# Conditioned transformer block with two feed-forward layers, retention and attention branches

A Trainium2 kernel in Tile, and a series of changes to it. Each change is traced through the code, then its result is given.

The kernel runs 256 tokens, in two halves of 128, through a modulated feed-forward layer, a mixer with retention and attention branches, a second feed-forward layer and a final norm. Most projections split weights and activations into high and low F32R parts, and `products` adds three matmuls per block into PSUM tiles, most of them of the pool `psa`. `down_product` handles a projection back to `x_sb`: its last four blocks run under `tc.manual_schedule`, the first token half is finished ahead of the second, and the `tail` matmuls for the second half are handed to `after`, which also does the norm that follows. Pools with fixed buffer counts (`slots` 4, `asp` 2, `back` 4, `raws` 4, `psa` 4) hold the operands and sums, and Tile orders every reuse of a buffer behind the last reader of the tile that had it.

## The inputs

The reference program's inputs, by name, type and shape:

~~~text
x: float32 [1, 256, 2048]
c: float32 [1, 2048]
w_ada: float32 [1, 2048, 18432]
b_ada: float32 [1, 18432]
norm_ffn1: float32 [1, 2048]
w_ffn1_gu: float32 [1, 2048, 11264]
w_ffn1_down: float32 [1, 5632, 2048]
norm_mix: float32 [1, 2048]
w_in: float32 [1, 2048, 13312]
w_ret_branch: float32 [1, 2048, 2048]
w_swa_branch: float32 [1, 2048, 2048]
w_out: float32 [1, 2048, 2048]
sinks: float32 [1, 32]
norm_ffn2: float32 [1, 2048]
w_ffn2_gu: float32 [1, 2048, 11264]
w_ffn2_down: float32 [1, 5632, 2048]
norm_final: float32 [2048]
~~~

## The kernel

This version passes the check below. Parts that the changes do not touch are left out, as marked.

~~~python
from contextlib import ExitStack
import numpy as np
import concourse.bass as bass
import concourse.tile as tile
from concourse import mybir
from concourse._compat import with_exitstack
F32 = mybir.dt.float32
F32R = mybir.dt.float32r
U16 = mybir.dt.uint16
AF = mybir.ActivationFunctionType
ALU = mybir.AluOpType
AX = mybir.AxisListType
PSUM = bass.MemoryType.PSUM
P = 128
S = 256
D = 2048
DFF = 5632
NT = S // P
KD = D // P
KF = DFF // P
CH = 512
KB = 4
EPS = 1e-6
RAWS = 4
EARLY = 8
RH, RDK, RDV = 8, 128, 256
QH, KVH, HD = 32, 8, 64
O_RQ, O_RK, O_RV, O_RG = 0, 1024, 2048, 4096
O_SQ, O_SK, O_SV, O_GR, O_GS = 6144, 8192, 8704, 9216, 11264
C_ID = 0
C_COS = C_ID + P
C_SIN = C_COS + NT * 64
C_MASK = C_SIN + NT * 64
C_DEC = C_MASK + 3 * P
C_END = C_DEC + RH * 2 * P
# ... lines 36 to 89 left out
):
# ... lines 91 to 93 left out
    one = ctx.enter_context(tc.tile_pool(name="one", bufs=1))
    raws = ctx.enter_context(tc.tile_pool(name="raws", bufs=RAWS))
    wsp = ctx.enter_context(tc.tile_pool(name="wsp", bufs=3))
    asp = ctx.enter_context(tc.tile_pool(name="asp", bufs=2))
    slots = ctx.enter_context(tc.tile_pool(name="slots", bufs=4))
    tmp = ctx.enter_context(tc.tile_pool(name="tmp", bufs=5))
    flat = ctx.enter_context(tc.tile_pool(name="flat", bufs=3))
    back = ctx.enter_context(tc.tile_pool(name="back", bufs=4))
    two = ctx.enter_context(tc.tile_pool(name="two", bufs=2))
    psa = ctx.enter_context(tc.tile_pool(name="psa", bufs=4, space=PSUM))
    psm = ctx.enter_context(tc.tile_pool(name="psm", bufs=2, space=PSUM))
    psd = ctx.enter_context(tc.tile_pool(name="psd", bufs=2, space=PSUM))
    HALF = -0.5
    uid = [0]
    def nm(s):
        uid[0] += 1
        return f"{s}_{uid[0]}"
    def acc_bank():
        return psa.tile([P, CH], F32, tag="acc", name=nm("pa"))
    def bank():
        return psm.tile([P, CH], F32, tag="ps", name=nm("ps"))
    def side_bank():
        return psd.tile([P, CH], F32, tag="pd", name=nm("pd"))
    def t512():
        return tmp.tile([P, CH], F32, tag="t512", name=nm("t"))
    def a512():
        return t512()
    def slot():
        return slots.tile([P, KD * S], F32, tag="slot", name=nm("slot"))
    def small(n, tag):
        return two.tile([P, n], F32, tag=tag, name=nm(tag))
    small_c = one.tile([P, C_DEC], F32, tag="small_c", name="small_c")
    ident = small_c[:, C_ID : C_ID + P]
    c_row = one.tile([P, D], F32, tag="row", name="c_row")[0:1, :]
# ... lines 128 to 130 left out
    def small_loads():
        nc.scalar.dma_start(ident, consts[:, C_ID : C_ID + P])
        nc.scalar.dma_start(rows[:, P : 2 * P], b_rows[:P])
        nc.scalar.dma_start(rows[:KD, :P], norm_ffn1[0].rearrange("(k p) -> k p", p=P))
        for i, src in enumerate((norm_mix, norm_ffn2)):
            nc.gpsimd.dma_start(
                rows[i * KD : (i + 1) * KD, 3 * P :], src[0].rearrange("(k p) -> k p", p=P)
            )
        nc.gpsimd.dma_start(rows[: 9 * KD - P, 2 * P : 3 * P], b_rows[P:])
    x_sb = one.tile([P, NT, D], F32, tag="x", name="x_sb")
    eps = one.tile([P, 1], F32, tag="eps", name="eps")
# ... lines 142 to 144 left out
    sink_b = one.tile([P, QH], F32, tag="sink", name="sink_b")
    cact = one.tile([P, D], F32, tag="cact", name="cact")
    def spread(j):
        pt = acc_bank()
        nc.tensor.matmul(pt, ones, c_row[:, j * CH : (j + 1) * CH], start=True, stop=True)
        nc.scalar.activation(cact[:, j * CH : (j + 1) * CH], pt, AF.Silu)
    gains = one.tile([P, 3, KD], F32, tag="gains", name="gains")
    bcols = one.tile([P, 9, KD], F32, tag="bcols", name="bcols")
    all_b = bcols.rearrange("p m k -> p (m k)")
    def columns_first():
        pt = bank()
        nc.tensor.transpose(pt[:, :KD], rows[:KD, :P], ident[:KD, :KD])
        nc.tensor.transpose(pt[:, P : 2 * P], rows[:, P : 2 * P], ident)
        nc.scalar.mul(gains[:, 0, :], pt[:, :KD], HALF)
        nc.scalar.copy(all_b[:, :P], pt[:, P : 2 * P])
    def columns_rest():
        pt = bank()
        n, at = 2 * KD, 9 * KD - P
        with tc.issue_after(newest[-1]):
            nc.tensor.transpose(pt[:, :n], rows[:n, 3 * P :], ident[:n, :n])
            nc.tensor.transpose(
                pt[:, P : P + at], rows[:at, 2 * P : 3 * P], ident[:at, :at]
            )
        nc.vector.tensor_copy(gains[:, 1:, :].rearrange("p g k -> p (g k)"), pt[:, :n])
        nc.vector.tensor_copy(all_b[:, P:], pt[:, P : P + at])
        for m in (4, 7):
            nc.vector.tensor_scalar_add(bcols[:, m, :], bcols[:, m, :], 1.0)
    modc = one.tile([P, 9, KD], F32, tag="modc", name="modc")
    AQ = 4
    def ada_load(m, k, w, loads=1):
        src = w_ada[(m * KD + k) * P : (m * KD + k + 1) * P, :]
        for i in range(loads):
            at = slice(i * D // loads, (i + 1) * D // loads)
            nc.sync.dma_start(w[:, at], src[:, at])
# ... lines 179 to 190 left out
    def ada_sums():
        return two.tile([P, KD, AQ], F32, tag="sums", name=nm("sums"))
# ... lines 193 to 203 left out
    def raw_row():
        raw = raws.tile([P, KB, CH], F32, tag="raw", name=nm("raw"))
        return raw.rearrange("p k n -> p (k n)")
    def two_rows(both=None):
        both = slot() if both is None else both
        turn = [both[:, :D], both[:, D:]]
        def place():
            turn.append(turn.pop(0))
            return turn[-1]
        return place
# ... lines 214 to 236 left out
    def gate_out(m, row):
        ps = bank()
        nc.tensor.transpose(ps[:KD, :P], modc[:, m, :], ident)
        flat = t512()[:KD, :P]
        nc.scalar.mul(flat, ps[:KD, :P], row)
        nc.gpsimd.dma_start(gate_d[m // 3].rearrange("(k p) -> k p", p=P), flat)
    def gate_row():
        return one.tile([P, D], F32, tag="row", name=nm("row"))
    gate_d = [tc.dram_tile([D], F32, name=f"gate_d{i}") for i in range(3)]
    def gate_load(row, m):
        return nc.gpsimd.dma_start(row, gate_d[m // 3][None, :].broadcast_to([P, D]))
    pace = {"steps": iter(()), "rate": 0.0, "due": 0.0, "behind": None}
    def set_pace(outputs, halves, place, ahead):
        assert next(pace["steps"], None) is None
        pace["steps"] = conditioning(outputs, place, pace["behind"])
        pace["rate"] = len(outputs) * KD * AQ / halves
        pace["due"] = 0.0
        pace["ahead"] = ahead
    def tick():
        pace["due"] += pace["rate"]
        while pace["due"] >= 1.0:
            pace["due"] -= 1.0
            next(pace["steps"], None)
    turns = []
    def turn_step():
        for one_turn in list(turns):
            if next(one_turn, turns) is turns:
                turns.remove(one_turn)
    def soon(one_turn):
        next(one_turn)
        turns.append(one_turn)
    side = []
    def step():
        while side:
            try:
                next(side[0])
                break
            except StopIteration:
                side.pop(0)
    def load(w, kb, c0):
        raw = raws.tile([P, KB, CH], F32, tag="raw", name=nm("raw"))
        nc.sync.dma_start(raw, w[c0 // CH, :, kb * KB : (kb + 1) * KB, :])
        return raw
    def products(banks, ah, al, wh, wl, starts, ends, halves=range(NT)):
        n = ah.shape[1]
        for j in range(n):
            first, last = starts and j == 0, ends and j == n - 1
            for t in halves:
                ts = slice(t * P, (t + 1) * P)
                ps = banks[t]
                nc.tensor.matmul(ps, ah[:, j, ts], wh[:, j, :], start=first, stop=False)
                nc.tensor.matmul(ps, al[:, j, ts], wh[:, j, :], start=False, stop=False)
                newest.append(
                    nc.tensor.matmul(
                        ps, ah[:, j, ts], wl[:, j, :], start=False, stop=last
                    ).ins
                )
                del newest[:-1]
    def split(pool, tag, src, n, hi_engine="act"):
        k = src.shape[1]
        hi = pool.tile([P, 2, n], F32R, tag=tag + "h", name=nm(tag + "h"))[:, :k, :]
        lo = pool.tile([P, 2, n], F32R, tag=tag + "l", name=nm(tag + "l"))[:, :k, :]
        cast.append(nc.scalar.copy(hi, src).ins)
        del cast[:-1]
        low.append(nc.vector.tensor_sub(lo, src, hi.bitcast(F32)).ins)
        del low[:-1]
        return hi, lo
    cast, low, newest = [], [], []
    def pair_tile():
        return asp.tile([P, 2, CH], F32, tag="a", name=nm("a"))
    class Held:
        def __init__(self):
            self.hi = one.tile([P, KD, S], F32R, tag="hh", name=nm("hh"))
            self.lo = one.tile([P, KD, S], F32R, tag="hl", name=nm("hl"))
        def pair(self, k2):
            return self.hi[:, 2 * k2 : 2 * k2 + 2, :], self.lo[:, 2 * k2 : 2 * k2 + 2, :]
    class Whole:
        def __init__(self, tiles):
            self.tiles = tiles
        def pair(self, k2, home=None):
            t = self.tiles[k2 * 2 // KD]
            j = (2 * k2) % KD
            v = t.rearrange("p (k s) -> p k s", s=S)[:, j : j + 2, :]
            if home is None:
                both = pair_tile()
                home = [both[:, i].bitcast(F32R) for i in range(2)]
            hi, lo = (one_half.rearrange("p (k s) -> p k s", k=2) for one_half in home)
            nc.scalar.copy(hi, v)
            nc.vector.tensor_sub(lo, v, hi.bitcast(F32))
            return hi, lo
    class Kept(Whole):
        def __init__(self, tiles, home):
            super().__init__(tiles)
            self.home = home.rearrange("p i (h n) -> p (i h) n", h=2)
            self.made = {}
        def pair(self, k2, home=None):
            if k2 < 4:
                return super().pair(k2, home)
            if k2 not in self.made:
                both = self.home[:, k2 - 4, :].rearrange("p (i n) -> p i n", i=2)
                self.made[k2] = super().pair(k2, [both[:, i] for i in range(2)])
            return self.made[k2]
    def gemm_part(act, w, col0s, banks, kb, KT, ahead=None, close=None):
        pairs = [act.pair(kb * 2 + h) for h in range(2)]
        for i, c0 in enumerate(col0s):
            raw = None if ahead else load(w, kb, c0)
            for h in range(2):
                if ahead:
                    wh, wl = ahead[h]
                else:
                    wh, wl = split(wsp, "w", raw[:, 2 * h : 2 * h + 2, :], CH)
                ah, al = pairs[h]
                ends = kb * KB + 2 * h + 2 == KT or (i == close and h == 1)
                products(banks[i], ah, al, wh, wl, kb + h == 0, ends)
                tick()
            turn_step()
    def gemm(act, w, col0s, KT=KD, ahead=None):
        banks = [[acc_bank() for _ in range(NT)] for _ in col0s]
        for kb in range(KT // KB):
            gemm_part(act, w, col0s, banks, kb, KT, None if kb else ahead)
            step()
        return banks
    def home_tile():
        return slots.tile([P, 2, KD * P], F32R, tag="slot", name=nm("home"))
    def views_of(home):
        return [home[:, i].rearrange("p (k n) -> p k n", n=CH) for i in range(2)]
    def home_views():
        return views_of(home_tile())
    def at_first_use(make):
        made = []
        def get():
            if not made:
                made.append(make())
            return made[0]
        return get
    def weight(w, kb, c0, home=None):
        raw = load(w, kb, c0)
        def part(h):
            src = raw[:, 2 * h : 2 * h + 2, :]
            if home is None:
                return split(wsp, "w", src, CH)
            hi, lo = (home[i][:, 2 * h : 2 * h + 2, :] for i in range(2))
            nc.scalar.copy(hi, src)
            nc.vector.tensor_sub(lo, src, hi.bitcast(F32))
            return hi, lo
        return part
    def weight_by_parts(w, kb, c0, home=None):
        raw = load(w, kb, c0)
        made = {}
        def high(h):
            if home is None:
                made[h] = [
                    wsp.tile([P, 2, CH], F32R, tag=tag, name=nm(tag)) for tag in ("wh", "wl")
                ]
            else:
                views = home()
                made[h] = [view[:, 2 * h : 2 * h + 2, :] for view in views]
            nc.scalar.copy(made[h][0], raw[:, 2 * h : 2 * h + 2, :])
        def low(h):
            hi, lo = made[h]
            pace["behind"] = nc.vector.tensor_sub(
                lo, raw[:, 2 * h : 2 * h + 2, :], hi.bitcast(F32)
            )
        return high, low, made
    def transpose_to(dest, src_of, n, ps=None):
        ps = ps or bank()
        for j in range(n):
            nc.tensor.transpose(ps[:, j * P : (j + 1) * P], src_of(j), ident)
        nc.any.tensor_copy(dest, ps[:, : n * P])
    def words(t):
        return t.bitcast(U16).rearrange("p (n i) -> p n i", i=2)
    def turn_by_dma(dest, src, pool=flat, tag="flat"):
        held = {}
        def apart():
            planes = pool.tile([P, CH], F32, tag=tag, name=nm("flat"))
            planes = planes.bitcast(U16).rearrange("p (i n) -> p i n", i=2)
            with tc.issue_after(cast[-1]):
                for i in range(2):
                    nc.scalar.copy(planes[:, i, :], words(src)[:, :, i])
            held["planes"] = planes
        def turn():
            turned = back.tile([P, 2, KB, P], U16, tag="back", name=nm("back"))
            nc.sync.dma_start_transpose(
                turned.rearrange("p i k n -> p (i k) n"),
                held["planes"].rearrange("p i n -> p (i n)"),
            )
            held["turned"] = turned
        into = dest.bitcast(U16).rearrange("p k (s i) -> p k s i", i=2)
        def together():
            with tc.issue_after(cast[-1]):
                for i in range(2):
                    nc.scalar.copy(into[:, :, :, i], held["turned"][:, i])
        return apart, turn, together
    def rsqrt(v, n):
        r = small(n, f"rs{n}")
        q = small(n, f"rq{n}")
        nc.scalar.activation(r, v, AF.Sqrt)
        nc.vector.reciprocal(r, r)
# ... lines 435 to 441 left out
    def flat_tile():
        return flat.tile([P, CH], F32, tag="flat", name=nm("flat"))
    def square_sum(dest, src, unread=side_bank):
        nc.scalar.activation(unread(), src, AF.Square, accum_out=dest)
    def root_table():
        nc.scalar.activation(small(1, "root"), eps, AF.Abs_reciprocal_sqrt)
    def mean_of_three(ssq, t):
        b = small(1, "base")
        nc.vector.tensor_reduce(
            out=b, in_=ssq[:, t * 4 : t * 4 + 3], axis=AX.X, op=ALU.add
        )
        nc.vector.tensor_scalar(
            out=b, in0=b, scalar1=1.0 / D, scalar2=EPS, op0=ALU.mult, op1=ALU.add
        )
        return b
    class Root:
        def __init__(self, ssq, t):
            self.base = mean_of_three(ssq, t)
            self.last = ssq[:, t * 4 + 3 : t * 4 + 4]
            self.r, self.v, self.q = (small(1, tag) for tag in ("rs1", "var", "rq1"))
        def root(self):
            nc.scalar.activation(
                self.r, self.last, AF.Abs_reciprocal_sqrt, bias=self.base, scale=1.0 / D
            )
        def mean(self):
            nc.vector.tensor_scalar(
                out=self.v, in0=self.last, scalar1=1.0 / D, scalar2=self.base,
                op0=ALU.mult, op1=ALU.add,
            )
        def near(self):
            nc.vector.scalar_tensor_tensor(
                out=self.q, in0=self.v, scalar=self.r, in1=self.r, op0=ALU.mult, op1=ALU.mult
            )
        def nearer(self):
            nc.vector.scalar_tensor_tensor(
                out=self.r, in0=self.q, scalar=-3.0, in1=self.r, op0=ALU.add, op1=ALU.mult
            )
        def all(self):
            for piece in (self.root, self.mean, self.near, self.nearer):
                piece()
            return self.r
    def modulated(h, k, src, m_shift):
        nc.scalar.activation(
            h, src, AF.Identity,
            bias=modc[:, m_shift, k : k + 1], scale=modc[:, m_shift + 1, k : k + 1],
        )
    def parts_of_h(held, k, h):
        h = h.rearrange("p (k s) -> p k s", s=S)
        nc.scalar.copy(held.hi[:, k : k + 2, :], h)
        nc.vector.tensor_sub(held.lo[:, k : k + 2, :], h, held.hi[:, k : k + 2, :].bitcast(F32))
    def add_gated(bank, t, c0, gate, ssq):
        y = t512()
        xs = x_sb[:, t, c0 : c0 + CH]
        nc.vector.tensor_mul(y, bank, gate[:, c0 : c0 + CH])
        nc.vector.tensor_add(xs, xs, y)
        if ssq is None:
            return
        ci = c0 // CH
        square_sum(ssq[:, t * 4 + ci : t * 4 + ci + 1], xs)
    def later(work, then=None, quick=False):
        (a0, t0, m0), (a1, t1, m1) = work
        order = [a0, a1, None, None, None, t0, t1, None, m0]
        for f in order[:7] + order[7 + quick :]:
            yield
            if f is not None:
                f()
        m1()
        if then is not None:
            then()
    def later_by_pairs(work):
        for apart, _, _ in work:
            apart()
        for _ in range(5):
            yield
        for a in range(0, len(work), 2):
            for which in (1, 2):
                yield
                for parts in work[a : a + 2]:
                    parts[which]()
    def later_by_three(work):
        (a0, t0, m0), (a1, t1, m1), (a2, t2, m2), (a3, t3, m3) = work
        yield
        for fs in (
            (a0,), (a1,), (a2,), (), (t0, t1), (t2,), (a3,), (m0,), (m1,), (m2,), (), (t3,),
            (), (m3,),
        ):
            for f in fs:
                f()
            yield
    def later_at_once(work):
        for which, steps in enumerate((4, 1, 0)):
            for parts in work:
                parts[which]()
            for _ in range(steps):
                yield
    def swiglu_up(banks_g, banks_u, tiles, ci, parts=None, by_dma=False):
        k0 = ci * KB
        dest = tiles[k0 // KD].rearrange("p (k s) -> p k s", s=S)
        kk = k0 % KD
        work = []
        for t in range(NT):
            s = t512()
            g, u = banks_g[t], banks_u[t]
            if parts is not None:
                nc.vector.tensor_add(s, g, parts[0][t])
                nc.vector.tensor_add(parts[1][t], u, parts[1][t])
# ... lines 548 to 550 left out
            if by_dma:
                work.append(turn_by_dma(dest[:, kk : kk + KB, t * P : (t + 1) * P], s))
                continue
            transpose_to(
                dest[:, kk : kk + KB, t * P : (t + 1) * P],
                lambda j: s[:, j * P : (j + 1) * P],
                KB,
            )
        if work:
            turns.append(later(work))
    def ffn_up(held, w, tiles, first, bg=None, turned=(), ahead=None):
        for ci in range(first, DFF // CH):
            bg = bg or gemm(held, w, [ci * CH])[0]
            bu = gemm(held, w, [DFF + ci * CH], ahead=ahead)[0]
            swiglu_up(bg, bu, tiles, ci, by_dma=ci in turned)
            bg = ahead = None
    ORDERED = {mybir.EngineType.PE, mybir.EngineType.DVE, mybir.EngineType.Activation}
    def spare_of(held):
        return [
            t[:, KD // 2 :, :].rearrange("p (k a) s -> p k (a s)", a=2)
            for t in (held.hi, held.lo)
        ]
    def down_product(act, w, gate, KT, spare, before, after, parted=False):
        ssq = small(NT * 4, "ssq")
        banks = gemm(act, w, [0, CH], KT=KT)
        for i in range(2):
            for t in range(NT):
                add_gated(banks[i][t], t, i * CH, gate, ssq)
        c0s = [2 * CH, 3 * CH]
        banks = [[acc_bank() for _ in range(NT)] for _ in c0s]
        nb = KT // KB
        for kb in range(nb - 4):
            gemm_part(act, w, c0s, banks, kb, KT, close=1 if parted and kb == nb - 5 else None)
        if parted:
            for t in range(NT):
                add_gated(banks[1][t], t, c0s[1], gate, None)
            banks[1] = [acc_bank() for _ in range(NT)]
        with tc.manual_schedule(engines=ORDERED):
            a, b = nb - 2, nb - 1
            kept = isinstance(act, Kept)
            if not kept:
                home = home_tile().rearrange("p i (h n) -> p (i h) n", h=2)
            pairs, late = {}, {}
            def place(kb, h):
                if kept and kb >= a:
                    return None
                if kb >= a:
                    halves = home[:, (kb - a) * 2 + h].rearrange("p (i n) -> p i n", i=2)
                    return [halves[:, i] for i in range(2)]
                if kb == a - 1:
                    return None
                return [back.tile([P, CH], F32R, tag="back", name=nm("back")) for _ in range(2)]
            for kb in (a - 2, a - 1, a, b):
                wt = weight(w, kb, c0s[0])
                pairs[kb] = []
                for h in range(2):
                    pairs[kb].append(act.pair(kb * 2 + h, place(kb, h)))
                    products(
                        banks[0], *pairs[kb][h], *wt(h), kb + h == 0, kb == b and h == 1
                    )
                n = {a - 2: a - 2, a - 1: a, a: b, b: a - 1}[kb]
                wt = weight(
                    w, n, c0s[1], spare if n == a - 2 else None if n < a else home_views()
                )
                late[n] = [(n, h, wt(h)) for h in range(2)]
            steps = [step for kb in (a - 2, a, a - 1, b) for step in late[kb]]
            def last(t, which, to=None, cs=slice(0, CH)):
                to = banks[1] if to is None else to
                for kb, h, (wh, wl) in which:
                    starts = kb == a - 2 and h == 0 if parted else kb + h == 0
                    products(
                        to, *pairs[kb][h], wh[:, :, cs], wl[:, :, cs],
                        starts, kb == b and h == 1, [t],
                    )
            last(0, steps)
            before()
            root_table()
            for t in range(NT):
                add_gated(banks[0][t], t, c0s[0], gate, ssq)
            c0, y = c0s[1], {}
            if parted:
                cols = [slice(i * CH // 2, (i + 1) * CH // 2) for i in range(2)]
                ends = [banks[1][1], bank()]
                def half_done(i):
                    cs = cols[i]
                    yh = t512()[:, cs]
                    xs = x_sb[:, 1, c0 + cs.start : c0 + cs.stop]
                    nc.vector.tensor_mul(
                        yh, ends[i][:, cs], gate[:, c0 + cs.start : c0 + cs.stop]
                    )
                    nc.vector.tensor_add(xs, xs, yh)
                    dest = small(1, "base2") if i == 0 else ssq[:, 7:8]
                    nc.scalar.activation(
                        flat_tile()[:, cs], xs, AF.Square, accum_out=dest
                    )
                    return dest
                after(
                    [Root(ssq, t) for t in range(NT)],
                    (lambda t: add_gated(banks[1][t], t, c0, gate, ssq), half_done),
                    [
                        lambda i=i: last(1, steps, [None, ends[i][:, cols[i]]], cols[i])
                        for i in range(2)
                    ],
                )
                return
            def gated(t):
                y[t] = t512()
                nc.vector.tensor_mul(y[t], banks[1][t], gate[:, c0 : c0 + CH])
            def added(t):
                xs = x_sb[:, t, c0 : c0 + CH]
                nc.vector.tensor_add(xs, xs, y[t])
            def squared(t):
                square_sum(
                    ssq[:, t * 4 + 3 : t * 4 + 4], x_sb[:, t, c0 : c0 + CH], flat_tile
                )
            after(
                [Root(ssq, t) for t in range(NT)],
                (gated, added, squared),
                [lambda i=i: last(1, steps[i : i + 1]) for i in range(8)],
            )
    ORDER = """
# ... lines 672 to 679 left out
    ON_ACT = (2, 3, 3, 3, 2, 3, 3, 3)
    def into_norm(m_shift, w, c0, c1):
        held = Held()
        banks = []
        ahead = {}
        parts = {}
        def before():
            wt = weight(w, 0, c0, home_views())
            for h in range(2):
                parts[0, h] = wt(h)
        def after(roots, adding, tail):
            gated, added, squared = adding
            wide = {"w1": weight_by_parts(w, 1, c0)}
            wide["w2"] = weight_by_parts(w, 2, c0, at_first_use(home_views))
            wide["w3"] = weight_by_parts(w, 3, c0, at_first_use(home_views))
            wide["x"] = weight_by_parts(w, 0, c1)
            xn, hs, ps = {}, {}, {}
            def norm(t, kb):
                xn[t, kb] = flat_tile()
                xs = x_sb[:, t, kb * CH : (kb + 1) * CH]
                nc.vector.tensor_scalar(
                    out=xn[t, kb], in0=xs, scalar1=roots[t].r, scalar2=HALF,
                    op0=ALU.mult, op1=ALU.mult,
                )
            def turn(t, kb):
                ps[t, kb] = bank(), side_bank()
                for j in range(KB):
                    js = slice(j * P, (j + 1) * P)
                    to = ps[t, kb][j >= ON_ACT[t * 4 + kb]]
                    nc.tensor.transpose(to[:, js], xn[t, kb][:, js], ident)
            def mods(t, kb, on_act):
                if (t, kb) not in hs:
                    hs[t, kb] = t512()
                for j in range(KB):
                    if (j < ON_ACT[t * 4 + kb]) != on_act:
                        continue
# ... lines 716 to 729 left out
            def of_held(t, kb):
                ks, ts = slice(kb * KB, (kb + 1) * KB), slice(t * P, (t + 1) * P)
                h4 = hs[t, kb].rearrange("p (k s) -> p k s", s=P)
                return h4, held.hi[:, ks, ts], held.lo[:, ks, ts]
            def high(t, kb):
                h4, hi, _ = of_held(t, kb)
                nc.scalar.copy(hi, h4)
            def low(t, kb):
                h4, hi, lo = of_held(t, kb)
                nc.vector.tensor_sub(lo, h4, hi.bitcast(F32))
            def head(t, kb, h):
                if not banks:
                    banks.extend(acc_bank() for _ in range(NT))
                k2 = kb * 2 + h
                products(
                    banks, *held.pair(k2), *parts[kb, h], k2 == 0, 2 * k2 + 2 == KD, [t]
                )
# ... lines 747 to 771 left out
    behind = [[back.tile([P, CH], F32, tag="back", name=nm("back")) for _ in range(NT)] for _ in range(2)]
    def part_of(n):
        if n < 2:
            return behind[n]
        if n >= 14:
            return [beside[n - 14][:, t, :] for t in range(NT)]
        at = ((n - 2) % 4) * NT * CH
        return [part[(n - 2) // 4][:, at + t * CH : at + (t + 1) * CH] for t in range(NT)]
    early = [ada_sums() for _ in range(2)]
    rows_of = {}
    def place(m, k):
        if k < 1:
            rows_of[m, k] = raw_row()
        else:
            ring.append(ring.pop(0))
            rows_of[m, k] = ring[-1]
        ada_load(m, k, rows_of[m, k], 2 if k < 2 else 1)
    firsts = (2 * EARLY - 1, 2 * EARLY - 2)
    def first_tile(i, k):
        n = firsts[i]
        c0 = (n % 2) * DFF + (n // 2) * CH
        at = 2 * i + k
        nc.sync.dma_start(first_raw[:, at, :], gu[c0 // CH, :, k, :])
# ... lines 795 to 799 left out
    first_raw = raws.tile([P, KB, CH], F32, tag="raw", name=nm("raw"))
# ... lines 801 to 847 left out
    def end_of(m, k):
        dest = modc[:, m, k : k + 1]
        nc.vector.scalar_tensor_tensor(
            out=dest, in0=early[m][:, k, 0:1], scalar=early[m][:, k, 1:2],
            in1=bcols[:, m, k : k + 1], op0=ALU.add, op1=ALU.add,
        )
        if m:
            nc.vector.tensor_mul(dest, dest, gains[:, 0, k : k + 1])
    def whole_products(k, h):
        for i, n in enumerate(firsts):
            for t in range(NT):
                nc.tensor.matmul(
                    banks[n][t], h[:, k * S + t * P : k * S + (t + 1) * P],
                    first_raw[:, 2 * i + k, :], start=k == 0, stop=k == 1,
                )
# ... lines 863 to 910 left out
    def load_blocks(n, ks):
        raw = raws.tile([P, KB, CH], F32, tag="raw", name=nm("raw"))
        c0 = (n % 2) * DFF + (n // 2) * CH
        nc.sync.dma_start(raw[:, : len(ks), :], gu[c0 // CH, :, ks[0] : ks[-1] + 1, :])
        return raw
    def visit(n, ks, ends, ticks=False):
        starts = n not in banks
        if starts:
            banks[n] = [acc_bank() for _ in range(NT)]
        raw_of = [(load_blocks(n, part), part) for part in (ks[:KB], ks[KB:]) if part]
        pieces = [
            (raw[:, a : a + 2, :], part[a : a + 2])
# ... lines 923 to 925 left out
        for raw, part in pieces:
            a, b = part[0] - ks[0], part[-1] + 1 - ks[0]
            hl = slice(part[0], part[-1] + 1)
            wh, wl = split(wsp, "w", raw[:, : len(part), :], CH)
            products(
                banks[n],
                held.hi[:, hl, :],
                held.lo[:, hl, :],
                wh,
                wl,
                starts and a == 0,
                b == len(ks) and ends,
            )
            if ticks:
                tick()
    def to_parts(n):
        for p, b in zip(part_of(n), banks.pop(n)):
            if n in moved:
                nc.vector.tensor_add(p, p, b)
            else:
                with tc.issue_after(cast[-1]):
                    nc.scalar.copy(p, b)
        moved.add(n)
    ROWS_FFN1 = [(2, None, 0.5), (4, 1, None), (3, None, None)]
    row_ring = []
    def place_row():
        return row_ring[0]() if row_ring else raw_row()
    for g, ks in enumerate(groups):
        final = g == len(groups) - 1
        if final:
            set_pace(ROWS_FFN1, 32 * 192 // 32, place_row, 1)
        order = chunks if (len(groups) - g) % 2 else chunks[::-1]
        coming = iter(()) if final else group(groups[g + 1], 1 if g == 0 else 2)
        due = 0 if final else 2 * len(groups[g + 1])
        stay = () if final else order[-2:]
        for i, n in enumerate(order):
            if g == 0 and n in firsts:
                continue
            visit(n, ks, n not in stay, final)
            if final:
                turn_step()
            last = len(order) - 2
            if g == 0:
                by = [min(due, -(-j * due // 12)) for j in (i - 2, i - 1)]
                by = by[1] - by[0]
            else:
                by = (i + 1) * due // last - i * due // last if i < last else i == last
            for _ in range(by + (g == 0 and i == last)):
                next(coming, None)
            if g == 0:
                for m in {2: firsts[:1], 3: (order[2], firsts[1])}.get(i, order[i - 1 : i]):
                    if m not in stay:
                        to_parts(m)
                if i == 3:
                    columns_rest()
            if n in stay or g == 0:
                continue
            if not final:
                to_parts(n)
            elif n % 2:
                swiglu_up(
                    banks.pop(n - 1),
                    banks.pop(n),
                    tiles,
                    n // 2,
                    (part_of(n - 1), part_of(n)),
                    n // 2 % 2 == 1,
                )
    gate = gate_row()
    tiles.append(slot())
    row_ring.append(two_rows())
    pace["rate"] = (192 - 32) / 117
    pace["ahead"] = AQ
    ffn_up(held, gu, tiles, EARLY, turned=range(EARLY, DFF // CH))
    gate_in = gate_load(gate, 2)
    wi = w_in[0]
    held, head, ahead, *calls = into_norm(3, wi, O_SK, O_SV)
    down_product(Whole(tiles), dn, gate, KF, spare_of(held), *calls)
    x_d = tc.dram_tile([NT, P, D], F32, name="x_d")
    for t in range(NT):
        nc.gpsimd.dma_start(x_d[t], x_sb[:, t, :])
    soft = one.tile([P, NT * D], F32, tag="x", name="soft")
    planes_of = one.tile([P, D], F32, tag="row", name="planes_of")
    RATE_SOFT, RATE_AFTER = 0.25, 0.95
    row_ring.clear()
    set_pace([(7, 2, None), (6, None, None), (5, None, 1.0)], 192 / 0.95, place_row, 2)
    def rows_beside():
        for _ in range(7):
            yield
        row_ring.append(two_rows(one.tile([P, 2 * D], F32, tag="x", name="rows_x")))
        pace["ahead"] = AQ
    def in_chunk(c0):
        return gemm(held, wi, [c0])[0]
    with tc.issue_after(gate_in.ins):
        nc.gpsimd.dma_start(small_c[:, C_COS:], consts[:, C_COS:C_DEC])
# ... lines 1021 to 1026 left out
    for t in range(NT):
        for g in range(2):
            kd = t512()
            nc.vector.tensor_copy(
                kd.rearrange("p (h a d) -> p h a d", h=4, a=2),
# ... lines 1032 to 1038 left out
    turns.append(later_by_three(work))
    b = gemm(held, wi, [O_SV], ahead=ahead)[0]
    for t in range(NT):
        nc.any.tensor_copy(sv[:, t, :], b[t])
    qo = slot().rearrange("p (k s) -> p k s", s=S)
    mask = small_c[:, C_MASK : C_MASK + 3 * P]
    QUADS, HQ = QH // 4, 4
# ... lines 1046 to 1104 left out
    def quad_apart():
        with tc.issue_after(cast[-1]):
            for a in range(2):
                src = logits[:, 2 * a : 2 * a + 2, :].rearrange("p h n -> p (h n)")
                for i in range(2):
                    nc.scalar.copy(planes[:, a, i, :], words(src)[:, :, i])
# ... lines 1111 to 1121 left out
    def quad_together(turned):
        for a in range(2):
            into = turned_p[:, 2 * a : 2 * a + 2].rearrange("p h b q -> p (h b q)")
            with tc.issue_after(low[-1]):
                for i in range(2):
                    nc.vector.tensor_copy(
                        words(into)[:, :, i], turned[a][:, i * 2 * W3 : (i + 1) * 2 * W3]
                    )
# ... lines 1130 to 1144 left out
    def softmax_heads():
        turned = {}
        for at in range(4 * (QUADS + 1) + 2):
# ... lines 1148 to 1156 left out
            if part == 3 and g >= 1:
                quad_together(turned.pop(g - 1))
                if g == QUADS:
                    dec.append(one.tile([P, D], F32, tag="row", name="dec"))
# ... lines 1161 to 1171 left out
        def asking(ci=ci):
            asked.add(ci)
            if ci == 0:
                pace["rate"] = RATE_SOFT
                side.append(softmax_heads())
# ... lines 1177 to 1257 left out
    def gates(p):
        sg = slot().rearrange("p (g i t n) -> p g i t n", g=2, i=2, t=NT)
        for g, off in ((0, O_GR), (1, O_GS)):
            for i in range(2):
                b = in_chunk(off + (2 * p + i) * CH)
                for t in range(NT):
                    nc.scalar.activation(sg[:, g, i, t, :], b[t], AF.Sigmoid)
        return sg
# ... lines 1266 to 1269 left out
    for ci in range(4):
        b = in_chunk(O_RG + ci * CH)
        work = []
        for t in range(NT):
            u = t512()
            nc.scalar.activation(u, b[t], AF.Silu)
            nc.vector.tensor_mul(u, u, vo[:, t, ci * CH : (ci + 1) * CH])
            work.append(turn_by_dma(rot[:, ci * 4 : ci * 4 + 4, t * P : (t + 1) * P], u))
        soon(later(work, quick=ci == 3))
    gate = gate_row()
    mt = slot().rearrange("p (k s) -> p k s", s=S)
    a_ret = Whole([rot.rearrange("p k s -> p (k s)")])
    a_swa = Whole([qo.rearrange("p k s -> p (k s)")])
    for p in range(2):
        sg = first if p == 0 else gates(p)
        c0s = [(2 * p + i) * CH for i in range(2)]
        for g, a, w in ((1, a_swa, w_swa_branch), (0, a_ret, w_ret_branch)):
            assert g == 1 or not turns
            banks = gemm(a, w[0], c0s)
            for i in range(2):
                for t in range(NT):
                    nc.vector.tensor_mul(sg[:, g, i, t, :], sg[:, g, i, t, :], banks[i][t])
        work = []
        for i in range(2):
            for t in range(NT):
                m = sg[:, 0, i, t, :]
                nc.vector.tensor_add(m, m, sg[:, 1, i, t, :])
                k0 = (2 * p + i) * KB
                dest = mt[:, k0 : k0 + KB, t * P : (t + 1) * P]
                if p == 0 or i == 1:
                    work.append(turn_by_dma(dest, m, tmp, "t512"))
                    continue
                transpose_to(dest, lambda j: m[:, j * P : (j + 1) * P], KB)
        soon(later_by_pairs(work) if p == 0 else later_at_once(work))
    gate_load(gate, 5)
    x_sb = one.tile([P, NT, D], F32, tag="x", name="x_sb")
    for t in range(NT):
        nc.gpsimd.dma_start(x_sb[:, t, :], x_d[t])
    a_m = Kept([mt.rearrange("p k s -> p (k s)")], home_tile())
    held, head, ahead, *calls = into_norm(6, w_ffn2_gu[0], 0, DFF)
    down_product(a_m, w_out[0], gate, KD, spare_of(held), *calls)
    gate = gate_row()
    tiles = [slot() for _ in range(3)]
    set_pace([(8, None, 0.5)], 150, two_rows(), AQ)
    pace["due"] = -5.0
    ffn_up(held, w_ffn2_gu[0], tiles, 0, head, range(DFF // CH), ahead)
    gf = one.tile([P, KD * S], F32, tag="hh", name="gf")[:, :D]
    spare = one.tile([P, 2, KD * P], F32R, tag="hl", name="spare")
    nc.gpsimd.dma_start(gf, norm_final[None, :].broadcast_to([P, D]))
    gate_load(gate, 8)
    def final(roots, adding, tail):
        whole, half_done = adding
        for t in range(NT):
            o = [t512() for _ in range(4)]
            def scaled(ci, part=slice(0, CH)):
                cs = slice(ci * CH + part.start, ci * CH + part.stop)
                to = o[ci][:, part]
                if ci != 1:
                    nc.vector.tensor_mul(to, x_sb[:, t, cs], gf[:, cs])
                else:
                    nc.vector.scalar_tensor_tensor(
                        out=to, in0=x_sb[:, t, cs], scalar=HALF, in1=gf[:, cs],
                        op0=ALU.mult, op1=ALU.mult,
                    )
# ... lines 1334 to 1340 left out
            else:
                first = half_done(0)
                scaled(3, slice(0, CH // 2))
                base = roots[t].base
                nc.vector.scalar_tensor_tensor(
                    out=base, in0=first, scalar=1.0 / D, in1=base, op0=ALU.mult, op1=ALU.add
                )
                half_done(1)
                scaled(3, slice(CH // 2, CH))
            r = roots[t].all()
# ... lines 1351 to 1360 left out
    down_product(
        Whole(tiles), w_ffn2_down[0], gate, KF, views_of(spare), lambda: None, final, True
    )
_INS = [
# ... lines 1365 to 1382 left out
_BY_CHUNK = [
# ... lines 1384 to 1392 left out
_OUTS = [((1, S, D), "float32")]
def kernel(**inputs):
# ... lines 1395 to 1409 left out
    for name, v in given.items():
        a = _np.ascontiguousarray(v)
        arrays[f"in_{name}_dram"] = a
        args.append(
            nc.dram_tensor(
# ... lines 1415 to 1417 left out
    for i, (shape, dtype) in enumerate(_OUTS):
        dt = _mybir.dt.from_np(_np.dtype(dtype))
        args.append(nc.dram_tensor(f"out_{i}_dram", shape, dt, kind="ExternalOutput").ap())
# ... lines 1421 to 1426 left out
~~~

## The check

Each version is built for the chip and then run in the instruction-level simulator with its race detector on. The run must end, and the outputs must be finite and agree with the reference within bounds. A version can fail by a data race (a PSUM bank conflict among them), a semaphore race, a deadlock, NaN or inf, wrong values, a read of memory that it has not written, or a refusal by the build. The simulator fills memory that was never written with NaN and refuses most reads of bytes that still belong to an earlier tile. Tile gives a tile its slot at its first write; tiles of one tag take their slots in the order in which the code first writes them, while other ready work may be reordered; a deadlock over slots is found when the kernel is built.

## Change 1, to the kernel above

~~~diff
--- before.py
+++ after.py
@@ -592,7 +592,7 @@
                 home = home_tile().rearrange("p i (h n) -> p (i h) n", h=2)
             pairs, late = {}, {}
             def place(kb, h):
-                if kept and kb >= a:
+                if kept:
                     return None
                 if kb >= a:
                     halves = home[:, (kb - a) * 2 + h].rearrange("p (i n) -> p i n", i=2)
@@ -617,10 +617,9 @@
             def last(t, which, to=None, cs=slice(0, CH)):
                 to = banks[1] if to is None else to
                 for kb, h, (wh, wl) in which:
-                    starts = kb == a - 2 and h == 0 if parted else kb + h == 0
                     products(
                         to, *pairs[kb][h], wh[:, :, cs], wl[:, :, cs],
-                        starts, kb == b and h == 1, [t],
+                        kb + h == 0, kb == b and h == 1, [t],
                     )
             last(0, steps)
             before()
~~~

The change makes `place` return None for every block of a `Kept` operand, and makes `last` set its start flag from `kb + h == 0` in the parted case too. Two things are to be checked: whether the two `asp` buffers hold every pair that `last` still reads, and whether the first matmul into each bank that `last` fills in the parted case starts its accumulation group.

In the `w_out` call `KT` is 16, so `nb` is 4, `a` is 2 and `b` is 3. `Kept.pair` sends `k2 < 4` to `Whole.pair`, and there a None home calls `pair_tile()`, tag `a`, two buffers. With `place` returning None at `kb` 0 as well as 1, `k2` 0 to 3 want four such tiles. All four stay in `pairs`, because `last(0, steps)` and the later `last(1, ...)` read each of them.

`k2` 0 and 1 take both buffers, and `nc.scalar.copy(hi, v)` for `k2` 2 needs a third. A buffer comes free only after the `last` matmuls. PE, kept in written order by `tc.manual_schedule(engines=ORDERED)`, must first do the `products` of `kb` 1, which read `k2` 2. The copy waits for `last`, `last` for `products`, and `products` for the copy.

The start flag is a second fault. In the parted call the re-allocated `banks[1]` and `ends[1]` first see `kb` 7, so `kb + h == 0` never starts them. Only a run would show that; the slot circle already stops the build.

Verdict: it deadlocks.

Result: the version deadlocked.

~~~text
DeadlockException: Deadlock detected!
Tile gf_16206 (needed by I-16208, InstDMACopy from kernel.py::1317) is waiting for a slot of tag 'hh' of pool 'one' (bufs=1); all of that tag's slots are held by hh_2104_12114.
Tile a_2178_12495 (needed by I-12496, InstTensorCopy from kernel.py::324) is waiting for a slot of tag 'a' of pool 'asp' (bufs=2); all of that tag's slots are held by a_2170_12449, a_2173_12468.
Tile raw_2193_12581 (needed by I-12582, InstDMACopy from kernel.py::278) is waiting for a slot of tag 'raw' of pool 'raws' (bufs=4); all of that tag's slots are held by raw_2177_12493, raw_2185_12534, raw_2186_12540, raw_2192_12575.
If the tiles on a line above must be live at the same time, raise bufs= for their tag or give some of them another tag.
  line 1420, in kernel: with _tile.TileContext(nc, schedule_with_timeline_sim=True) as tc:
~~~

## Change 2, to the kernel above

~~~diff
--- before.py
+++ after.py
@@ -325,18 +325,18 @@
             nc.vector.tensor_sub(lo, v, hi.bitcast(F32))
             return hi, lo
     class Kept(Whole):
-        def __init__(self, tiles, home):
+        def __init__(self, tiles, homes):
             super().__init__(tiles)
-            self.home = home.rearrange("p i (h n) -> p (i h) n", h=2)
+            self.homes = [
+                one_home.rearrange("p i (h n) -> p (i h) n", h=2) for one_home in homes
+            ]
             self.made = {}
         def pair(self, k2, home=None):
-            if k2 < 4:
-                return super().pair(k2, home)
             if k2 not in self.made:
-                both = self.home[:, k2 - 4, :].rearrange("p (i n) -> p i n", i=2)
+                both = self.homes[k2 // 4][:, k2 % 4, :].rearrange("p (i n) -> p i n", i=2)
                 self.made[k2] = super().pair(k2, [both[:, i] for i in range(2)])
             return self.made[k2]
-    def gemm_part(act, w, col0s, banks, kb, KT, ahead=None, close=None):
+    def gemm_part(act, w, col0s, banks, kb, KT, ahead=None):
         pairs = [act.pair(kb * 2 + h) for h in range(2)]
         for i, c0 in enumerate(col0s):
             raw = None if ahead else load(w, kb, c0)
@@ -346,8 +346,9 @@
                 else:
                     wh, wl = split(wsp, "w", raw[:, 2 * h : 2 * h + 2, :], CH)
                 ah, al = pairs[h]
-                ends = kb * KB + 2 * h + 2 == KT or (i == close and h == 1)
-                products(banks[i], ah, al, wh, wl, kb + h == 0, ends)
+                products(
+                    banks[i], ah, al, wh, wl, kb + h == 0, kb * KB + 2 * h + 2 == KT
+                )
                 tick()
             turn_step()
     def gemm(act, w, col0s, KT=KD, ahead=None):
@@ -494,8 +495,6 @@
         xs = x_sb[:, t, c0 : c0 + CH]
         nc.vector.tensor_mul(y, bank, gate[:, c0 : c0 + CH])
         nc.vector.tensor_add(xs, xs, y)
-        if ssq is None:
-            return
         ci = c0 // CH
         square_sum(ssq[:, t * 4 + ci : t * 4 + ci + 1], xs)
     def later(work, then=None, quick=False):
@@ -570,6 +569,14 @@
             t[:, KD // 2 :, :].rearrange("p (k a) s -> p k (a s)", a=2)
             for t in (held.hi, held.lo)
         ]
+    def gated_added_squared(banks, c0, gate, ssq):
+        def all_of(t):
+            y = t512()
+            xs = x_sb[:, t, c0 : c0 + CH]
+            nc.vector.tensor_mul(y, banks[t], gate[:, c0 : c0 + CH])
+            nc.vector.tensor_add(xs, xs, y)
+            square_sum(ssq[:, t * 4 + 3 : t * 4 + 4], xs, flat_tile)
+        return all_of
     def down_product(act, w, gate, KT, spare, before, after, parted=False):
         ssq = small(NT * 4, "ssq")
         banks = gemm(act, w, [0, CH], KT=KT)
@@ -580,11 +587,7 @@
         banks = [[acc_bank() for _ in range(NT)] for _ in c0s]
         nb = KT // KB
         for kb in range(nb - 4):
-            gemm_part(act, w, c0s, banks, kb, KT, close=1 if parted and kb == nb - 5 else None)
-        if parted:
-            for t in range(NT):
-                add_gated(banks[1][t], t, c0s[1], gate, None)
-            banks[1] = [acc_bank() for _ in range(NT)]
+            gemm_part(act, w, c0s, banks, kb, KT)
         with tc.manual_schedule(engines=ORDERED):
             a, b = nb - 2, nb - 1
             kept = isinstance(act, Kept)
@@ -592,7 +595,7 @@
                 home = home_tile().rearrange("p i (h n) -> p (i h) n", h=2)
             pairs, late = {}, {}
             def place(kb, h):
-                if kept and kb >= a:
+                if kept:
                     return None
                 if kb >= a:
                     halves = home[:, (kb - a) * 2 + h].rearrange("p (i n) -> p i n", i=2)
@@ -617,10 +620,9 @@
             def last(t, which, to=None, cs=slice(0, CH)):
                 to = banks[1] if to is None else to
                 for kb, h, (wh, wl) in which:
-                    starts = kb == a - 2 and h == 0 if parted else kb + h == 0
                     products(
                         to, *pairs[kb][h], wh[:, :, cs], wl[:, :, cs],
-                        starts, kb == b and h == 1, [t],
+                        kb + h == 0, kb == b and h == 1, [t],
                     )
             last(0, steps)
             before()
@@ -630,25 +632,27 @@
             c0, y = c0s[1], {}
             if parted:
                 cols = [slice(i * CH // 2, (i + 1) * CH // 2) for i in range(2)]
-                ends = [banks[1][1], bank()]
+                last_banks = [banks[1][1], side_bank()]
                 def half_done(i):
                     cs = cols[i]
                     yh = t512()[:, cs]
                     xs = x_sb[:, 1, c0 + cs.start : c0 + cs.stop]
                     nc.vector.tensor_mul(
-                        yh, ends[i][:, cs], gate[:, c0 + cs.start : c0 + cs.stop]
+                        yh, last_banks[i][:, cs], gate[:, c0 + cs.start : c0 + cs.stop]
                     )
                     nc.vector.tensor_add(xs, xs, yh)
-                    dest = small(1, "base2") if i == 0 else ssq[:, 7:8]
+                    dest = ssq[:, 7:8]
+                    if i == 0:
+                        dest = small(1, "base2")
                     nc.scalar.activation(
                         flat_tile()[:, cs], xs, AF.Square, accum_out=dest
                     )
                     return dest
                 after(
                     [Root(ssq, t) for t in range(NT)],
-                    (lambda t: add_gated(banks[1][t], t, c0, gate, ssq), half_done),
+                    (gated_added_squared(banks[1], c0, gate, ssq), half_done),
                     [
-                        lambda i=i: last(1, steps, [None, ends[i][:, cols[i]]], cols[i])
+                        lambda i=i: last(1, steps, [None, last_banks[i][:, cols[i]]], cols[i])
                         for i in range(2)
                     ],
                 )
@@ -1305,7 +1309,7 @@
     x_sb = one.tile([P, NT, D], F32, tag="x", name="x_sb")
     for t in range(NT):
         nc.gpsimd.dma_start(x_sb[:, t, :], x_d[t])
-    a_m = Kept([mt.rearrange("p k s -> p (k s)")], home_tile())
+    a_m = Kept([mt.rearrange("p k s -> p (k s)")], [home_tile() for _ in range(2)])
     held, head, ahead, *calls = into_norm(6, w_ffn2_gu[0], 0, DFF)
     down_product(a_m, w_out[0], gate, KD, spare_of(held), *calls)
     gate = gate_row()
~~~

The change keeps all pairs of `Kept` in two home tiles, and lets the parted `down_product` run on without closing and re-allocating `banks[1]`, with `last_banks[1]` from `side_bank()`. Two things are to be checked: whether the four `slots` buffers cover both homes and every `home_views()` tile live with them, and whether `last_banks[1]` receives a started sum over all KT blocks.

In the `w_out` call `nb` is 4, `a` is 2 and `b` is 3. The two homes hold `k2` 0 to 3 and 4 to 7; all are made in the first `gemm`, after which `mt` is not read. The loop then gives `late[a]` and `late[b]` one `home_views()` tile each: two homes and two weight tiles fill the four `slots` buffers.

`before()` then calls `weight(w, 0, c0, home_views())`, a fifth tile, first written by `nc.scalar.copy(hi, src)`. The four holders are all read again by the `tail` calls, `last(1, steps[i : i + 1])`. Only `after` issues these, and it is called behind `before()` in a block whose PE, VectorE and ScalarE work is kept as written by `tc.manual_schedule(engines=ORDERED)`. The copy waits for a slot, the slots wait for `tail`, and `tail` is written behind the copy: before the `tail` calls that free a slot, PE has a transpose of the norm in `after`, and that norm waits for VectorE and ScalarE work behind the copy.

`last_banks[1]` is a second fault. It receives only `kb` 7 to 10 of the parted call, and `kb + h == 0` starts none of them. That needs a run to appear; the build stops first.

Verdict: it deadlocks.

Result: the version deadlocked.

~~~text
DeadlockException: Deadlock detected!
Tile gf_16191 (needed by I-16193, InstDMACopy from kernel.py::1322) is waiting for a slot of tag 'hh' of pool 'one' (bufs=1); all of that tag's slots are held by hh_2105_12115.
Tile home_2196_12658 (needed by I-12661, InstTensorCopy from kernel.py::380) is waiting for a slot of tag 'slot' of pool 'slots' (bufs=4); all of that tag's slots are held by home_2103_12113, home_2104_12114, home_2177_12518, home_2184_12559.
Tile raw_2214_12695 (needed by I-12696, InstDMACopy from kernel.py::278) is waiting for a slot of tag 'raw' of pool 'raws' (bufs=4); all of that tag's slots are held by raw_2197_12659, raw_2211_12689, raw_2212_12691, raw_2213_12693.
If the tiles on a line above must be live at the same time, raise bufs= for their tag or give some of them another tag.
[cut]
~~~

## Change 3, to the kernel above

~~~diff
--- before.py
+++ after.py
@@ -336,7 +336,7 @@
                 both = self.home[:, k2 - 4, :].rearrange("p (i n) -> p i n", i=2)
                 self.made[k2] = super().pair(k2, [both[:, i] for i in range(2)])
             return self.made[k2]
-    def gemm_part(act, w, col0s, banks, kb, KT, ahead=None, close=None):
+    def gemm_part(act, w, col0s, banks, kb, KT, ahead=None):
         pairs = [act.pair(kb * 2 + h) for h in range(2)]
         for i, c0 in enumerate(col0s):
             raw = None if ahead else load(w, kb, c0)
@@ -346,8 +346,9 @@
                 else:
                     wh, wl = split(wsp, "w", raw[:, 2 * h : 2 * h + 2, :], CH)
                 ah, al = pairs[h]
-                ends = kb * KB + 2 * h + 2 == KT or (i == close and h == 1)
-                products(banks[i], ah, al, wh, wl, kb + h == 0, ends)
+                products(
+                    banks[i], ah, al, wh, wl, kb + h == 0, kb * KB + 2 * h + 2 == KT
+                )
                 tick()
             turn_step()
     def gemm(act, w, col0s, KT=KD, ahead=None):
@@ -494,8 +495,6 @@
         xs = x_sb[:, t, c0 : c0 + CH]
         nc.vector.tensor_mul(y, bank, gate[:, c0 : c0 + CH])
         nc.vector.tensor_add(xs, xs, y)
-        if ssq is None:
-            return
         ci = c0 // CH
         square_sum(ssq[:, t * 4 + ci : t * 4 + ci + 1], xs)
     def later(work, then=None, quick=False):
@@ -570,6 +569,14 @@
             t[:, KD // 2 :, :].rearrange("p (k a) s -> p k (a s)", a=2)
             for t in (held.hi, held.lo)
         ]
+    def gated_added_squared(banks, c0, gate, ssq):
+        def all_of(t):
+            y = t512()
+            xs = x_sb[:, t, c0 : c0 + CH]
+            nc.vector.tensor_mul(y, banks[t], gate[:, c0 : c0 + CH])
+            nc.vector.tensor_add(xs, xs, y)
+            square_sum(ssq[:, t * 4 + 3 : t * 4 + 4], xs, flat_tile)
+        return all_of
     def down_product(act, w, gate, KT, spare, before, after, parted=False):
         ssq = small(NT * 4, "ssq")
         banks = gemm(act, w, [0, CH], KT=KT)
@@ -580,11 +587,7 @@
         banks = [[acc_bank() for _ in range(NT)] for _ in c0s]
         nb = KT // KB
         for kb in range(nb - 4):
-            gemm_part(act, w, c0s, banks, kb, KT, close=1 if parted and kb == nb - 5 else None)
-        if parted:
-            for t in range(NT):
-                add_gated(banks[1][t], t, c0s[1], gate, None)
-            banks[1] = [acc_bank() for _ in range(NT)]
+            gemm_part(act, w, c0s, banks, kb, KT)
         with tc.manual_schedule(engines=ORDERED):
             a, b = nb - 2, nb - 1
             kept = isinstance(act, Kept)
@@ -617,10 +620,9 @@
             def last(t, which, to=None, cs=slice(0, CH)):
                 to = banks[1] if to is None else to
                 for kb, h, (wh, wl) in which:
-                    starts = kb == a - 2 and h == 0 if parted else kb + h == 0
                     products(
                         to, *pairs[kb][h], wh[:, :, cs], wl[:, :, cs],
-                        starts, kb == b and h == 1, [t],
+                        kb + h == 0, kb == b and h == 1, [t],
                     )
             last(0, steps)
             before()
@@ -630,25 +632,27 @@
             c0, y = c0s[1], {}
             if parted:
                 cols = [slice(i * CH // 2, (i + 1) * CH // 2) for i in range(2)]
-                ends = [banks[1][1], bank()]
+                last_banks = [banks[1][1], side_bank()]
                 def half_done(i):
                     cs = cols[i]
                     yh = t512()[:, cs]
                     xs = x_sb[:, 1, c0 + cs.start : c0 + cs.stop]
                     nc.vector.tensor_mul(
-                        yh, ends[i][:, cs], gate[:, c0 + cs.start : c0 + cs.stop]
+                        yh, last_banks[i][:, cs], gate[:, c0 + cs.start : c0 + cs.stop]
                     )
                     nc.vector.tensor_add(xs, xs, yh)
-                    dest = small(1, "base2") if i == 0 else ssq[:, 7:8]
+                    dest = ssq[:, 7:8]
+                    if i == 0:
+                        dest = small(1, "base2")
                     nc.scalar.activation(
                         flat_tile()[:, cs], xs, AF.Square, accum_out=dest
                     )
                     return dest
                 after(
                     [Root(ssq, t) for t in range(NT)],
-                    (lambda t: add_gated(banks[1][t], t, c0, gate, ssq), half_done),
+                    (gated_added_squared(banks[1], c0, gate, ssq), half_done),
                     [
-                        lambda i=i: last(1, steps, [None, ends[i][:, cols[i]]], cols[i])
+                        lambda i=i: last(1, steps, [None, last_banks[i][:, cols[i]]], cols[i])
                         for i in range(2)
                     ],
                 )
~~~

The change drops the early close and re-allocation of `banks[1]` in the parted `down_product`, takes `last_banks[1]` from `side_bank()`, and adds `gated_added_squared` for the first half. Two things are to be checked: whether the two `psd` buffers serve `last_banks[1]` beside the `side_bank()` tiles of `square_sum`, and whether the columns read from `last_banks[1]` hold a started sum over all KT blocks.

`psd` has two buffers. The two `add_gated(banks[0][t], ...)` calls each write one `side_bank()` tile through `square_sum`; ScalarE writes it once and nothing reads it, so it is released at once. `gated_added_squared` uses `flat_tile`. `last_banks[1]` is the next tile of the tag and takes over the buffer of `t` 0, whose bytes still hold squares. A buffer is there.

In the parted call `nb` is 11. `gemm_part` sums `kb` 0 to 6 into `banks[1]`, started at `kb` 0, and `last` adds `kb` 7 to 10: complete for `t` 0 and for the left columns of `t` 1. The right columns, 256 to 511, go to `last_banks[1]`, whose first step is `kb` 7, so `kb + h == 0` is false and no matmul there starts a group.

The Trainium skill's PSUM page says that such a matmul adds wherever `has_written` is set, and that ScalarE writes leave the bits alone. `turn` transposes `j` 3 into columns 384 to 511 of `side_bank()` tiles, which sets them. The first matmul therefore reads the earlier square tile's bytes. Blocks 0 to 6 are missing too, but that shows only in later values.

Verdict: it reads memory that it has not written, or goes out of bounds.

Result: the version read memory that it had not written, or went out of bounds.

~~~text
RuntimeError: Attempt to read data for psum tensor pd_3078_17842 (id: 406) accessed memory that's potentially conflicting with
  - pd_3075_17835 (line 116, id: 404)
~~~

## Change 4, to the kernel above

~~~diff
--- before.py
+++ after.py
@@ -972,13 +972,11 @@
                 by = (i + 1) * due // last - i * due // last if i < last else i == last
             for _ in range(by + (g == 0 and i == last)):
                 next(coming, None)
-            if g == 0:
-                for m in {2: firsts[:1], 3: (order[2], firsts[1])}.get(i, order[i - 1 : i]):
-                    if m not in stay:
-                        to_parts(m)
-                if i == 3:
-                    columns_rest()
-            if n in stay or g == 0:
+            if g == 0 and i in (2, 3):
+                to_parts(firsts[i - 2])
+            if g == 0 and i == 3:
+                columns_rest()
+            if n in stay:
                 continue
             if not final:
                 to_parts(n)
@@ -1305,7 +1303,7 @@
     x_sb = one.tile([P, NT, D], F32, tag="x", name="x_sb")
     for t in range(NT):
         nc.gpsimd.dma_start(x_sb[:, t, :], x_d[t])
-    a_m = Kept([mt.rearrange("p k s -> p (k s)")], home_tile())
+    a_m = Whole([mt.rearrange("p k s -> p (k s)")])
     held, head, ahead, *calls = into_norm(6, w_ffn2_gu[0], 0, DFF)
     down_product(a_m, w_out[0], gate, KD, spare_of(held), *calls)
     gate = gate_row()
~~~

The change moves each group-0 chunk to its parts right after its own visit, and makes `a_m` a `Whole` in place of a `Kept`. Two things are to be checked: whether the four `psa` buffers are released in an order that lets each group-0 visit get its banks, and whether the four `slots` buffers cover `mt`, `home` and the `home_views()` tiles in `down_product`.

`whole_products` keeps chunks 15 and 14, the `firsts`, in two `psa` tiles and two `psd` tiles; the removed table leaves positions 0 and 1 of `order` to them. The visit at `i` 2 needs two more `psa` tiles, which are free. `to_parts(firsts[0])` is written behind it, as in the kernel above, and its copies wait for sums closed by `stop=k == 1` and for `cast[-1]`, the visit's weight copy. That copy needs a raw tile and one of three `wsp` buffers, no bank, so two banks come free. `to_parts(n)` then returns the visit's two before the visit at `i` 3, and `to_parts(firsts[1])` frees the two `psd` tiles. Each later visit takes two and gives two back; the two chunks of `stay` end with four.

With `Whole`, `kept` is false and `home` holds the pairs of `kb` 2 and 3. `late[a]` is claimed at `kb` 1, then `home` and `late[b]` at `kb` 2: with `mt`, four `slots` tiles. The last `pair` at `kb` 3 ends the reads of `mt`, and the `home_views()` of `before` takes that slot.

From there the four live tiles hold the same pairs and weights, with the same last readers, as with `Kept`, so `after` finds the same slots.

Verdict: it passes the check.

Result: the version passed the check.
